# A change to a kernel

A Trainium2 kernel in Tile for eight cores. Each change is traced through the code before it is run; then its result is given, and at the end why.

## The inputs

From the reference program:

~~~python
D_MODEL = 2048
BATCH = 1
SEQ = 1024
DEPTH = 1
N_MIXERS = 2
EPS = 1e-6
CONV_WIDTH = 3
CONV_DIM = D_MODEL
GLA_HEADS = 4
GLA_KEY_DIM = D_MODEL // 2
GLA_VAL_DIM = D_MODEL
GLA_HEAD_K = GLA_KEY_DIM // GLA_HEADS
GLA_HEAD_V = GLA_VAL_DIM // GLA_HEADS
GLA_GATE_RANK = 16
GATE_LOGIT_NORMALIZER = 16.0
GLA_CHUNK = 64
GLA_IN_DIM = 2 * GLA_KEY_DIM + 2 * GLA_VAL_DIM + GLA_GATE_RANK
kernel_name = "hybrid_shortconv_gla_interleaved"
_drawn_inputs = setup_float32
def setup_float32(seed: int = 0) -> dict:
    key = jax.random.key(0)
    ks = jax.random.split(key, 16)
    nrm = lambda k, shape, s: jax.random.normal(k, shape, jnp.float32) * s
    return {
        "x": nrm(ks[0], (BATCH, SEQ, D_MODEL), 1.0),
        "norm0_w": 1.0 + nrm(ks[1], (D_MODEL,), 0.02),
        "conv0_w_in": nrm(ks[2], (D_MODEL, 4 * CONV_DIM), D_MODEL ** -0.5),
        "conv0_w_conv": nrm(ks[3], (CONV_DIM, CONV_WIDTH), CONV_WIDTH ** -0.5),
        "conv0_w_out": nrm(ks[4], (CONV_DIM, D_MODEL), CONV_DIM ** -0.5),
        "norm1_w": 1.0 + nrm(ks[5], (D_MODEL,), 0.02),
        "gla1_w_in": nrm(ks[6], (D_MODEL, GLA_IN_DIM), D_MODEL ** -0.5),
        "gla1_w_gk2": nrm(ks[7], (GLA_GATE_RANK, GLA_KEY_DIM), GLA_GATE_RANK ** -0.5),
        "gla1_b_gk2": nrm(ks[8], (GLA_KEY_DIM,), 0.01),
        "gla1_gn_w": 1.0 + nrm(ks[9], (GLA_HEAD_V,), 0.02),
        "gla1_w_out": nrm(ks[10], (GLA_VAL_DIM, D_MODEL), GLA_VAL_DIM ** -0.5),
        "norm_f_w": 1.0 + nrm(ks[11], (D_MODEL,), 0.02),
    }
def setup_float32(seed=0):
    import zlib
    import numpy as np
    out = dict(_drawn_inputs(seed))
    spreads = {}
    factors = {}
    for name, (base, spread) in spreads.items():
        noise = np.random.default_rng([zlib.crc32(name.encode()), seed]).standard_normal(out[name].shape)
        drawn = base * np.exp(spread * noise) if base else spread * noise
        out[name] = __import__('jax').numpy.asarray(drawn.astype(out[name].dtype))
    for name, factor in factors.items():
        out[name] = (out[name] * factor).astype(out[name].dtype)
    return out
def setup_inputs():
    return {k: jnp.asarray(v).astype(jnp.bfloat16) for k, v in setup_float32(0).items()}
~~~

## The kernel

This version passes the check below.

~~~python
import concourse.bass as bass
from concourse import mybir
F32 = mybir.dt.float32
BF16 = mybir.dt.bfloat16
ACT = mybir.ActivationFunctionType
ALU = mybir.AluOpType
AX = mybir.AxisListType
ENG = mybir.EngineType
R = 8
T = 1024
D = 2048
P = 128
KT = D // P
HT = 512
QT = 256
CW = D // R
NW = CW + 2
EPS = 1e-6
RG = [list(range(8))]
ORDER = (3, 1, 2, 0)
def input_shard_spec():
    eight = ("core_a", "core_b", "hbm")
    return {"conv0_w_out": (None, eight), "conv0_w_conv": (eight, None)}
def kernel(tc, ins, outs):
    nc = tc.nc
    x = ins["x"][0]
    w_in = ins["conv0_w_in"]
    w_out = ins["conv0_w_out"]
    w_conv = ins["conv0_w_conv"]
    n0 = ins["norm0_w"]
    nf = ins["norm_f_w"]
    out = outs[0][0]
    pid = nc.gpsimd.partition_id()
    with (
        tc.sbuf_pool(name="big", bufs=1) as big,
        tc.sbuf_pool(name="wk", bufs=2) as wk,
        tc.psum_pool(name="ps", bufs=8) as ps,
    ):
        n0_t = big.tile([P, KT], BF16, name="n0_t")
        n0_f = big.tile([P, KT], F32, name="n0_f")
        wc_t = big.tile([P, 2, 3], BF16, name="wc_t")
        wc_f = big.tile([P, 2, 3], F32, name="wc_f")
        nf_b = big.tile([P, CW], BF16, name="nf_b")
        xT = [big.tile([P, KT, HT], BF16, name=f"xT{h}") for h in range(2)]
        wt = big.tile([P, KT, 4, CW], BF16, name="wt")
        wo = big.tile([P, KT, CW], BF16, name="wo")
        x_own = big.tile([P, T // P, CW], BF16, name="x_own")
        ones = big.tile([P, P], F32, name="ones")
        warm = big.tile([P, HT], BF16, name="warm")
        eps_t = big.tile([P, 1], F32, name="eps_t")
        nc.vector.memset(warm[:], 0.0)
        nc.vector.memset(ones[:], 1.0 / D)
        nc.vector.memset(eps_t[:], EPS)
        with nc.allow_non_contiguous_dma(reason="small"):
            nc.scalar.dma_start(out=n0_t[:], in_=n0.rearrange("(k p) -> p k", p=P))
            nc.scalar.dma_start(out=wc_t[:], in_=w_conv.rearrange("(c p) w -> p c w", p=P))
        nc.vector.tensor_copy(n0_f[:], n0_t[:])
        nc.vector.tensor_copy(wc_f[:], wc_t[:])
        pieces = [(0, 1), (1, 1)] + [(k, 2) for k in range(2, KT, 2)]
        for k, n in pieces:
            nc.sync.dma_start_transpose(
                out=xT[0][:, k : k + n, :], in_=x[0:HT, k * P : (k + n) * P]
            )
            for g in range(4):
                nc.gpsimd.dma_start(
                    out=wt[:, k : k + n, g, :],
                    in_=w_in[k * P : (k + n) * P, bass.ds(pid * CW + g * D, CW)].rearrange(
                        "(k p) c -> p k c", p=P
                    ),
                )
            for j in range(k, k + n):
                nc.vector.tensor_scalar(
                    out=wt[:, j, :, :], in0=wt[:, j, :, :], scalar1=n0_f[:, j : j + 1],
                    scalar2=None, op0=ALU.mult,
                )
        for q in range(4):
            nc.sync.dma_start_transpose(
                out=xT[1][:, 4 * q : 4 * q + 4, :], in_=x[HT:T, q * 512 : (q + 1) * 512]
            )
        nc.gpsimd.dma_start(out=wo[:], in_=w_out.rearrange("(k p) c -> p k c", p=P))
        nc.gpsimd.dma_start(
            out=x_own[:], in_=x[:, bass.ds(pid * CW, CW)].rearrange("(t p) c -> p t c", p=P)
        )
        nc.gpsimd.dma_start(
            out=nf_b[:], in_=nf[bass.ds(pid * CW, CW)].unsqueeze(0).to_broadcast([P, CW])
        )
        PIECES = {"A": (0, HT, (0, 1)), "B1": (HT, QT, (0, 1)), "B2a": (HT + QT, QT, (0,)), "B2b": (HT + QT, QT, (1,))}
        y = {n: big.tile([P, len(c), t], BF16, name=f"y{n}") for n, (_, t, c) in PIECES.items()}
        ya = {n: big.tile([P, R, len(c), t], BF16, name=f"ya{n}") for n, (_, t, c) in PIECES.items()}
        FIN = [(0, 4), (4, 2), (6, 1), (7, 1)]
        snd = [big.tile([P, n, NW], BF16, name=f"snd{t}") for t, n in FIN]
        fin = [big.tile([P, R, n, NW], BF16, name=f"fin{t}") for t, n in FIN]
        cu = [big.tile([P, 2 + T], F32, name=f"cu{c}") for c in range(2)]
        for c in range(2):
            nc.vector.memset(cu[c][:, 0:2], 0.0)
        r_b = big.tile([P, T], F32, name="r_b")
        r2_b = big.tile([P, T], F32, name="r2_b")
        def warmup(n):
            pt = ps.tile([P, HT], F32, name="mm")
            for _ in range(n):
                nc.tensor.matmul(pt[:], lhsT=warm[:, 0:P], rhs=warm[:], start=True, stop=True)
        def squares(h):
            acc = wk.tile([P, HT], F32, name="acc")
            for k in range(KT):
                if k == 0:
                    nc.scalar.activation(acc[:], xT[h][:, k, :], ACT.Square)
                else:
                    sq = wk.tile([P, HT], F32, name="sq", bufs=2)
                    nc.scalar.activation(sq[:], xT[h][:, k, :], ACT.Square)
                    nc.vector.tensor_tensor(acc[:], acc[:], sq[:], op=ALU.add)
            return acc
        def stats(h, acc):
            st = ps.tile([P, HT], F32, name="mm")
            nc.tensor.matmul(st[:], lhsT=ones[:], rhs=acc[:], start=True, stop=True)
            s = slice(h * HT, (h + 1) * HT)
            nc.vector.tensor_scalar(r2_b[:, s], st[:], EPS, None, op0=ALU.add)
            nc.vector.reciprocal(r2_b[:, s], r2_b[:, s])
            nc.scalar.activation(r_b[:, s], r2_b[:, s], ACT.Sqrt)
        def mm_in(pt, g, c, t0, tn, ks):
            h, o = t0 // HT, t0 % HT
            for k in ks:
                nc.tensor.matmul(
                    pt[:, 0:tn], lhsT=wt[:, k, g, c * P : (c + 1) * P], rhs=xT[h][:, k, o : o + tn],
                    start=(k == 0), stop=(k == KT - 1),
                )
        def mix(pt, c, t0, tn, dst):
            rs, r2s = r_b[:, t0 : t0 + tn], r2_b[:, t0 : t0 + tn]
            def tmp(n):
                return wk.tile([P, HT], F32, name=n)[:, 0:tn]
            zr, szr, cr, v0, v1 = (tmp(n) for n in ("zr", "szr", "cr", "v0", "v1"))
            sz, v2, v3 = zr, v1, v1
            o = 2 + t0
            nc.vector.tensor_tensor(zr, pt[3][:, 0:tn], rs, op=ALU.mult)
            nc.scalar.activation(sz, zr, ACT.Silu)
            nc.gpsimd.tensor_tensor(szr, sz, rs, op=ALU.mult)
            nc.vector.tensor_tensor(cr, pt[1][:, 0:tn], r2s, op=ALU.mult)
            nc.vector.tensor_tensor(cu[c][:, o : o + tn], pt[2][:, 0:tn], cr, op=ALU.mult)
            nc.scalar.activation(v0, cu[c][:, o - 2 : o - 2 + tn], ACT.Copy, scale=wc_f[:, c, 0:1])
            nc.vector.scalar_tensor_tensor(
                v1, cu[c][:, o - 1 : o - 1 + tn], wc_f[:, c, 1:2], v0, op0=ALU.mult, op1=ALU.add
            )
            nc.vector.scalar_tensor_tensor(
                v2, cu[c][:, o : o + tn], wc_f[:, c, 2:3], v1, op0=ALU.mult, op1=ALU.add
            )
            nc.vector.tensor_tensor(v3, v2, szr, op=ALU.mult)
            for d, lo, n in dst:
                nc.vector.tensor_tensor(d, pt[0][:, lo : lo + n], v3[:, lo : lo + n], op=ALU.mult)
        def new():
            return ps.tile([P, HT], F32, name="mm")
        def group(c, t0, tn, dst):
            pt = {}
            for g in ORDER:
                pt[g] = new()
                mm_in(pt[g], g, c, t0, tn, range(KT))
            mix(pt, c, t0, tn, dst)
        def lhs_y(tt, k):
            r, c = k // 2, k % 2
            if tt < 4:
                return ya["A"][:, r, c, tt * P : (tt + 1) * P]
            if tt < 6:
                return ya["B1"][:, r, c, (tt - 4) * P : (tt - 3) * P]
            return ya["B2b" if c else "B2a"][:, r, 0, (tt - 6) * P : (tt - 5) * P]
        def mm_out(po, tt, ks, first, last):
            for i, k in enumerate(ks):
                nc.tensor.matmul(
                    po[:, 0:CW], lhsT=lhs_y(tt, k), rhs=wo[:, k, :],
                    start=(first and i == 0), stop=(last and i == len(ks) - 1),
                )
        def fin_of(tt):
            for i, (t, n) in enumerate(FIN):
                if t <= tt < t + n:
                    return i, tt - t
        def pre_norm(po, tt):
            i, j = fin_of(tt)
            s = snd[i]
            rs = wk.tile([P, CW], F32, name="rs")
            nc.vector.tensor_tensor(rs[:], po[:, 0:CW], x_own[:, tt, :], op=ALU.add)
            junk = wk.tile([P, CW], F32, name="junk")
            ssq = wk.tile([P, 1], F32, name="ssq")
            nc.scalar.activation(junk[:], rs[:], ACT.Square, accum_out=ssq[:])
            nc.vector.tensor_tensor(s[:, j, 0:CW], rs[:], nf_b[:], op=ALU.mult)
            nc.vector.tensor_copy(s[:, j, CW : CW + 1], ssq[:])
            nc.vector.tensor_tensor(s[:, j, CW + 1 : NW], ssq[:], s[:, j, CW : CW + 1], op=ALU.subtract)
        def finish(i):
            t0, n = FIN[i]
            for j in range(n):
                s1 = wk.tile([P, 1], F32, name="s1")
                nc.vector.tensor_reduce(s1[:], fin[i][:, :, j, CW:NW], axis=AX.XY, op=ALU.add)
                s2 = wk.tile([P, 1], F32, name="s2")
                nc.scalar.activation(s2[:], s1[:], ACT.Sqrt, scale=1.0 / D, bias=eps_t[:])
                s3 = wk.tile([P, 1], F32, name="s3")
                nc.vector.reciprocal(s3[:], s2[:])
                ob = wk.tile([P, R, CW], BF16, name="ob")
                nc.vector.tensor_scalar(ob[:], fin[i][:, :, j, 0:CW], s3[:], None, op0=ALU.mult)
                row = (t0 + j) * P
                nc.sync.dma_start(
                    out=out[row : row + P, :].rearrange("p (r c) -> p r c", r=R), in_=ob[:]
                )
        with (
            tc.manual_schedule(engines={ENG.PE}),
            tc.collective(
                replica_groups=RG,
                shared_outs=[t[:] for t in ya.values()] + [t[:] for t in fin],
                sems=len(PIECES) + len(FIN),
            ) as cc,
        ):
            sem_y = dict(zip(PIECES, cc.sems))
            sem_f = cc.sems[len(PIECES) :]
            def gather_y(n):
                inc = cc.remote_dma_broadcast_einops(
                    ya[n][:], y[n][:], remote_sem=sem_y[n], repeat="R p c t -> S p R c t"
                )
                cc.wait_inc(sem_y[n], inc, acquire=[ya[n][:]])
            def gather_f(i):
                inc = cc.remote_dma_broadcast_einops(
                    fin[i][:], snd[i][:], remote_sem=sem_f[i], repeat="R p t c -> S p R t c"
                )
                cc.wait_inc(sem_f[i], inc, acquire=[fin[i][:]])
            warmup(6)
            acc0 = squares(0)
            pt = {(g, c): new() for c in range(2) for g in ORDER if (g, c) != (0, 1)}
            for k in range(8):
                for (g, c), t in pt.items():
                    mm_in(t, g, c, 0, HT, [k])
            for i, ((g, c), t) in enumerate(pt.items()):
                mm_in(t, g, c, 0, HT, range(8, KT))
                if i == 0:
                    stats(0, acc0)
                if i == 3:
                    mix({g: pt[g, 0] for g in range(4)}, 0, 0, HT, [(y["A"][:, 0, :], 0, HT)])
            pt[0, 1] = new()
            mm_in(pt[0, 1], 0, 1, 0, HT, range(KT))
            mix({g: pt[g, 1] for g in range(4)}, 1, 0, HT, [(y["A"][:, 1, :], 0, HT)])
            gather_y("A")
            acc1 = squares(1)
            stats(1, acc1)
            group(0, HT, HT, [(y["B1"][:, 0, :], 0, QT), (y["B2a"][:, 0, :], QT, QT)])
            gather_y("B2a")
            for tt in range(4):
                po = new()
                mm_out(po, tt, range(KT), True, True)
                pre_norm(po, tt)
            gather_f(0)
            group(1, HT, QT, [(y["B1"][:, 1, :], 0, QT)])
            gather_y("B1")
            finish(0)
            group(1, HT + QT, QT, [(y["B2b"][:, 0, :], 0, QT)])
            gather_y("B2b")
            for tt in (4, 5):
                po = new()
                mm_out(po, tt, range(KT), True, True)
                pre_norm(po, tt)
            gather_f(1)
            p6, p7 = new(), new()
            mm_out(p6, 6, range(0, KT, 2), True, False)
            mm_out(p7, 7, range(0, KT, 2), True, False)
            mm_out(p6, 6, range(1, KT, 2), False, True)
            pre_norm(p6, 6)
            gather_f(2)
            mm_out(p7, 7, range(1, KT, 2), False, True)
            pre_norm(p7, 7)
            gather_f(3)
            for i in (1, 2, 3):
                finish(i)
~~~

## The check

Each version is built for the chip and then run in the instruction-level simulator with its race detector on. The run must end, and the outputs must be finite and agree with the reference within bounds. A version can fail by a data race, a semaphore race, a deadlock, NaN or inf, wrong values, a read of memory that it has not written, or a refusal by the build. The simulator fills memory that was never written with NaN and refuses most reads of bytes that still belong to an earlier tile. Tile gives a tile its slot at its first write; tiles of one tag take their slots in the order in which the code first writes them, while other ready work may be reordered; a deadlock over slots is found when the kernel is built.

## Change 1, to the kernel above

~~~diff
--- before.py
+++ after.py
@@ -1,5 +1,10 @@
 import concourse.bass as bass
-from concourse import mybir
+from concourse import bass_isa, mybir
+from concourse.libnrt import (
+    PhysicalAddress,
+    get_dma_mask_from_physical,
+    logical_to_physical_core_id,
+)
 F32 = mybir.dt.float32
 BF16 = mybir.dt.bfloat16
 ACT = mybir.ActivationFunctionType
@@ -36,7 +41,6 @@
         tc.sbuf_pool(name="wk", bufs=2) as wk,
         tc.psum_pool(name="ps", bufs=8) as ps,
     ):
-        n0_t = big.tile([P, KT], BF16, name="n0_t")
         n0_f = big.tile([P, KT], F32, name="n0_f")
         wc_t = big.tile([P, 2, 3], BF16, name="wc_t")
         wc_f = big.tile([P, 2, 3], F32, name="wc_f")
@@ -45,30 +49,25 @@
         wt = big.tile([P, KT, 4, CW], BF16, name="wt")
         wo = big.tile([P, KT, CW], BF16, name="wo")
         x_own = big.tile([P, T // P, CW], BF16, name="x_own")
-        ones = big.tile([P, P], F32, name="ones")
         warm = big.tile([P, HT], BF16, name="warm")
         eps_t = big.tile([P, 1], F32, name="eps_t")
         nc.vector.memset(warm[:], 0.0)
-        nc.vector.memset(ones[:], 1.0 / D)
         nc.vector.memset(eps_t[:], EPS)
-        with nc.allow_non_contiguous_dma(reason="small"):
-            nc.scalar.dma_start(out=n0_t[:], in_=n0.rearrange("(k p) -> p k", p=P))
-            nc.scalar.dma_start(out=wc_t[:], in_=w_conv.rearrange("(c p) w -> p c w", p=P))
-        nc.vector.tensor_copy(n0_f[:], n0_t[:])
-        nc.vector.tensor_copy(wc_f[:], wc_t[:])
+        n0_t = wk.tile([1, D], BF16, name="ob")
+        nc.scalar.dma_start(out=n0_t[:], in_=n0[:].unsqueeze(0))
+        one = big.tile([1, 1], BF16, name="one")
+        nc.vector.memset(one[:], 1.0)
+        w_g = w_in.rearrange("k (g c) -> k g c", g=4)
         pieces = [(0, 1), (1, 1)] + [(k, 2) for k in range(2, KT, 2)]
         for k, n in pieces:
             nc.sync.dma_start_transpose(
                 out=xT[0][:, k : k + n, :], in_=x[0:HT, k * P : (k + n) * P]
             )
-            for g in range(4):
+            for j in range(k, k + n):
                 nc.gpsimd.dma_start(
-                    out=wt[:, k : k + n, g, :],
-                    in_=w_in[k * P : (k + n) * P, bass.ds(pid * CW + g * D, CW)].rearrange(
-                        "(k p) c -> p k c", p=P
-                    ),
-                )
-            for j in range(k, k + n):
+                    out=wt[:, j, :, :],
+                    in_=w_g[j * P : (j + 1) * P, :, bass.ds(pid * CW, CW)],
+                )
                 nc.vector.tensor_scalar(
                     out=wt[:, j, :, :], in0=wt[:, j, :, :], scalar1=n0_f[:, j : j + 1],
                     scalar2=None, op0=ALU.mult,
@@ -77,6 +76,9 @@
             nc.sync.dma_start_transpose(
                 out=xT[1][:, 4 * q : 4 * q + 4, :], in_=x[HT:T, q * 512 : (q + 1) * 512]
             )
+        with nc.allow_non_contiguous_dma(reason="small"):
+            nc.sync.dma_start(out=wc_t[:], in_=w_conv.rearrange("(c p) w -> p c w", p=P))
+        nc.vector.tensor_copy(wc_f[:], wc_t[:])
         nc.gpsimd.dma_start(out=wo[:], in_=w_out.rearrange("(k p) c -> p k c", p=P))
         nc.gpsimd.dma_start(
             out=x_own[:], in_=x[:, bass.ds(pid * CW, CW)].rearrange("(t p) c -> p t c", p=P)
@@ -90,6 +92,8 @@
         FIN = [(0, 4), (4, 2), (6, 1), (7, 1)]
         snd = [big.tile([P, n, NW], BF16, name=f"snd{t}") for t, n in FIN]
         fin = [big.tile([P, R, n, NW], BF16, name=f"fin{t}") for t, n in FIN]
+        for f in fin:
+            nc.gpsimd.memset(f[:].rearrange("p r n c -> p (r n c)").bitcast(F32), 0.0)
         cu = [big.tile([P, 2 + T], F32, name=f"cu{c}") for c in range(2)]
         for c in range(2):
             nc.vector.memset(cu[c][:, 0:2], 0.0)
@@ -99,6 +103,12 @@
             pt = ps.tile([P, HT], F32, name="mm")
             for _ in range(n):
                 nc.tensor.matmul(pt[:], lhsT=warm[:, 0:P], rhs=warm[:], start=True, stop=True)
+            pn = ps.tile([P, HT], F32, name="mm")
+            for k in range(KT):
+                nc.tensor.matmul(
+                    pn[:, k : k + 1], lhsT=n0_t[:, k * P : (k + 1) * P], rhs=one[:], start=True, stop=True
+                )
+            nc.vector.tensor_copy(n0_f[:], pn[:, 0:KT])
         def squares(h):
             acc = wk.tile([P, HT], F32, name="acc")
             for k in range(KT):
@@ -110,10 +120,9 @@
                     nc.vector.tensor_tensor(acc[:], acc[:], sq[:], op=ALU.add)
             return acc
         def stats(h, acc):
-            st = ps.tile([P, HT], F32, name="mm")
-            nc.tensor.matmul(st[:], lhsT=ones[:], rhs=acc[:], start=True, stop=True)
             s = slice(h * HT, (h + 1) * HT)
-            nc.vector.tensor_scalar(r2_b[:, s], st[:], EPS, None, op0=ALU.add)
+            nc.gpsimd.partition_all_reduce(r2_b[:, s], acc[:], P, bass_isa.ReduceOp.add)
+            nc.vector.tensor_scalar(r2_b[:, s], r2_b[:, s], 1.0 / D, EPS, op0=ALU.mult, op1=ALU.add)
             nc.vector.reciprocal(r2_b[:, s], r2_b[:, s])
             nc.scalar.activation(r_b[:, s], r2_b[:, s], ACT.Sqrt)
         def mm_in(pt, g, c, t0, tn, ks):
@@ -212,10 +221,28 @@
                 )
                 cc.wait_inc(sem_y[n], inc, acquire=[ya[n][:]])
             def gather_f(i):
-                inc = cc.remote_dma_broadcast_einops(
-                    fin[i][:], snd[i][:], remote_sem=sem_f[i], repeat="R p t c -> S p R t c"
-                )
-                cc.wait_inc(sem_f[i], inc, acquire=[fin[i][:]])
+                for arm in tc.SwitchCoreId([ENG.Pool]):
+                    me = arm.logical % R
+                    root = logical_to_physical_core_id(arm.logical - me, arm.node_id_4, trn_type="TRN2")
+                    pa = PhysicalAddress.from_phys(root)
+                    mask = get_dma_mask_from_physical(arm.pa.phys, root)
+                    cc.remote_dma(
+                        fin[i][:, me, :, :], snd[i][:], remote_sem=sem_f[i],
+                        pid=pa.pnc, routing_id=pa.rid, dma_engine_mask=mask,
+                    )
+                    if me == 0:
+                        total = sum(
+                            bin(
+                                get_dma_mask_from_physical(
+                                    logical_to_physical_core_id(
+                                        arm.logical + q, arm.node_id_4, trn_type="TRN2"
+                                    ),
+                                    root,
+                                )
+                            ).count("1")
+                            for q in range(R)
+                        )
+                        cc.wait_inc(sem_f[i], total, acquire=[fin[i][:]])
             warmup(6)
             acc0 = squares(0)
             pt = {(g, c): new() for c in range(2) for g in ORDER if (g, c) != (0, 1)}
@@ -226,15 +253,18 @@
                 mm_in(t, g, c, 0, HT, range(8, KT))
                 if i == 0:
                     stats(0, acc0)
+                    acc1 = squares(1)
+                    stats(1, acc1)
                 if i == 3:
                     mix({g: pt[g, 0] for g in range(4)}, 0, 0, HT, [(y["A"][:, 0, :], 0, HT)])
             pt[0, 1] = new()
             mm_in(pt[0, 1], 0, 1, 0, HT, range(KT))
             mix({g: pt[g, 1] for g in range(4)}, 1, 0, HT, [(y["A"][:, 1, :], 0, HT)])
             gather_y("A")
-            acc1 = squares(1)
-            stats(1, acc1)
-            group(0, HT, HT, [(y["B1"][:, 0, :], 0, QT), (y["B2a"][:, 0, :], QT, QT)])
+            pt = {g: new() for g in ORDER}
+            for g in ORDER:
+                mm_in(pt[g], g, 0, HT, HT, range(KT))
+            mix(pt, 0, HT, HT, [(y["B1"][:, 0, :], 0, QT), (y["B2a"][:, 0, :], QT, QT)])
             gather_y("B2a")
             for tt in range(4):
                 po = new()
~~~

### Trace

1. The diff, hunk by hunk.
   - Imports: `bass_isa` and three routing helpers.
   - The `big` tile `n0_t` and `ones` are dropped. `n0_t` becomes a `[1, D]` BF16 tile of the `wk` tag `ob`. `one` `[1, 1]` is added.
   - `tensor_copy(n0_f[:], n0_t[:])` is removed from the top.
   - Weight loads: one DMA per row block `j` through the view `w_g`, replacing four per piece.
   - `wc_t` load and `wc_f` cast move after the transposes, on the sync queue.
   - Each `fin` tile gets a gpsimd memset through an F32 view.
   - `warmup` gains tile `pn` (tag `mm`), 16 matmuls into its columns 0..15, and `tensor_copy(n0_f[:], pn[:, 0:KT])`.
   - `stats`: the ones-matmul becomes `partition_all_reduce` on gpsimd.
   - `gather_f`: a broadcast becomes a per-core `remote_dma` to a root core, with the wait on the root only.
   - `squares(1)` and `stats(1, ...)` move earlier. `group(0, HT, ...)` is written out inline.

2. The tile `n0_t` under tag `ob`. Its bytes per partition are 2048 * 2 = 4096. `ob` in `finish` is `[P, R, CW]` = 8 * 256 * 2 = 4096 bytes, so the slot does not grow. `n0_t` is first written by the scalar-queue DMA, long before any `ob`. With `bufs=2`, the second `ob` to be written reuses its slot after the `pn` matmuls have read it. Those matmuls are early in PE order, so no slot cycle comes from here.

3. The transposing matmuls: `lhsT=n0_t[:, k * P : (k + 1) * P]` is `[1, 128]`, `rhs=one[:]` is `[1, 1]`, so the output is `[128, 1]` at `pn[:, k : k + 1]`. For k = 0, 7 and 15 the source columns are 0..127, 896..1023 and 1920..2047. Partition p of column k gets n0[k*128 + p], the same layout as the old `"(k p) -> p k"`. Each has `start=True`, which by the Trainium skill's PSUM page clears bits and not data over the bank, and nothing accumulates. Earlier columns keep their data, so the values put into `n0_f` are right.

4. Who writes `n0_f` before its first read? The reads stand in the pieces loop: `scalar1=n0_f[:, j : j + 1]`, for j = 0, then 1, then 2 and 3 together, up to 14 and 15. The loop is plain Python at the top of the kernel body. Before it the new code writes `warm`, `eps_t`, `n0_t` and `one`, and no line writes `n0_f`.
   - The old line `nc.vector.tensor_copy(n0_f[:], n0_t[:])` is a minus line with no counterpart before the loop.
   - The only remaining write is in `warmup`. That function is defined after the loop and is called once, at `warmup(6)`, inside the `with` block of the collective.

5. Could the scheduler place that copy ahead of the scalings? Dependencies are tracked in the order in which code issues accesses. The 16 `tensor_scalar` reads are issued first, and the `tensor_copy` into `n0_f` is issued later. That pair is a write after a read, so the copy is held behind the reads. Reordering ready work cannot turn it into a producer. `tc.manual_schedule(engines={ENG.PE})` fixes PE order only and opens after the loop.
   - At j = 0 the scaling of `wt[:, 0, :, :]` therefore takes a scalar from bytes that no instruction has written.
   - The tile has not even had its first write, at which it would get a slot.
   - This closes as a failure on every schedule. If the read ran all the same, NaN would enter `wt` and every in-projection.

6. The weight view. `w_in` is 2048 x 8192, and `"k (g c) -> k g c"` with g = 4 gives c = 2048. At j = 2, `w_g[256:384, :, pid*256 : +256]` is `[128, 4, 256]` and matches `wt[:, 2, :, :]`. Column g*2048 + pid*256 is the old `pid * CW + g * D`. The same bytes arrive.

7. `wc_f` in its later place: the load and cast come before `mix` in code order, and `mix` is the only reader. The order read then write that step 4 met does not recur here.

8. The `fin` memsets: per-partition elements are 8 * n * 258 = 8256, 4128, 2064 and 2064, all even, so the F32 view is whole. These are SBUF tiles, which gpsimd may write. They are issued before the collective opens. Whether its entry orders a peer's write behind the local memset is in lines not printed.

9. `stats`: `acc[:]` and `r2_b[:, s]` are F32 SBUF `[128, 512]`, so gpsimd touches no PSUM. The sum is then scaled by 1/D and EPS is added, as the 1/D matrix and the add did. With `acc` at two buffers, `acc0` and `acc1` both fit.

10. PSUM tags: `warmup` takes two `mm` tiles and the next seven make nine, so one reuses the bank of `pt`. That bank is free after the six warm matmuls. `st` is gone, so nothing else competes before `pt[0, 1]`.

11. `gather_f`: each core sends to `fin[i][:, me, :, :]` on its root, shaped `[P, n, 258]` like `snd[i]`. The root waits for a total summed over q = 0..7 from the mask bit counts. Cores with `me` other than 0 issue no wait and their `finish` reads the zeros of the memset: finite, but not the output. Which cores' outputs are compared, and what increment each mask bit gives, is not printed. Any fault here comes long after j = 0.

12. Weighing. The scaling loop reads `n0_f` before its only write, `tensor_copy(n0_f[:], pn[:, 0:KT])` in `warmup`. This is certain and is met at the first scaling. The root-only gather is a possible later fault on other cores. The forecast is a read of never-written memory on `n0_f`. A slot-order complaint by the build over the same read is the nearest alternative, and NaN is the next.

Verdict before the run: it reads memory that it has not written, or goes out of bounds (chance of passing: 3 in 100).

### Result

The version read memory that it had not written, or went out of bounds.

~~~text
concourse.bass_interp.WorkerFailure: Worker process crashed during simulation: 1 (exit code 1), 2 (exit code 1), 3 (exit code 1), 4 (exit code 1), 5 (exit code 1), 6 (exit code 1), 7 (exit code 1), 8 (exit code 1)
Worker 1 raised RuntimeError: Attempt to read data for sbuf tensor n0_f_105 (id: 6) accessed memory that's uninitialized
(The other workers' errors are in this exception's `raised`, and on stderr.)
~~~

## Trying a fix

Step 4 found this: `n0_f_105` in worker 1's message is the `n0_f` tile, scaled from in the pieces loop and first written in `warmup`. The 16 matmuls and their copy must precede that loop; `n0_t` and `one` are written just above it.

~~~diff
--- before.py
+++ after.py
@@ -58,4 +58,10 @@
         one = big.tile([1, 1], BF16, name="one")
         nc.vector.memset(one[:], 1.0)
+        pn = ps.tile([P, HT], F32, name="mm")
+        for k in range(KT):
+            nc.tensor.matmul(
+                pn[:, k : k + 1], lhsT=n0_t[:, k * P : (k + 1) * P], rhs=one[:], start=True, stop=True
+            )
+        nc.vector.tensor_copy(n0_f[:], pn[:, 0:KT])
         w_g = w_in.rearrange("k (g c) -> k g c", g=4)
         pieces = [(0, 1), (1, 1)] + [(k, 2) for k in range(2, KT, 2)]
@@ -104,10 +110,4 @@
             for _ in range(n):
                 nc.tensor.matmul(pt[:], lhsT=warm[:, 0:P], rhs=warm[:], start=True, stop=True)
-            pn = ps.tile([P, HT], F32, name="mm")
-            for k in range(KT):
-                nc.tensor.matmul(
-                    pn[:, k : k + 1], lhsT=n0_t[:, k * P : (k + 1) * P], rhs=one[:], start=True, stop=True
-                )
-            nc.vector.tensor_copy(n0_f[:], pn[:, 0:KT])
         def squares(h):
             acc = wk.tile([P, HT], F32, name="acc")
~~~

Each scaling now reads `n0_f` after its copy, so Tile makes it wait. `pn`, the warm tile and seven accumulators still make nine `mm` tiles over eight buffers; the ninth takes the slot of `pn`, freed by the copy. SBUF does not grow. The main remaining risk is the root-only gather: seven cores finish from zeros, which fails if their outputs are compared. The entry of the collective must also order the `fin` memsets before peer writes. Chance of passing: 73 in 100.

The patched version passed the check.

The pass confirms that filling `n0_f` before the pieces loop cures the fault; the patched version was not run on a chip. Every scaling now waits for the 16 matmuls and their copy. The patch gives up the place of those matmuls in `warmup`, under the manual PE schedule; defining and calling the whole of `warmup` before the loop would also put the write of `n0_f` ahead of its reads. The root-only gather and the `fin` memsets passed along with it, but no run tested either alone.

## Why change 1 failed

Tile tracks dependencies in the order in which code issues accesses, so a write issued after a read is held behind it and cannot feed it. The rule rests on the code's issue order and the message. In the original kernel `nc.vector.tensor_copy(n0_f[:], n0_t[:])` stood before the loop and protected the scalings. A chip would be harmed too: by the code, `wt` would be scaled by whatever bytes lay there instead of the norm weights.

The trace in hindsight. Step 4 decided it, and step 5 rightly held that no reordering could help. The order of the memsets against peers' writes (step 8), and which cores' outputs count and what a mask bit adds (step 11), rested on what is not printed. The root-only gather that step 11 raised stands unchanged in the patched version, so this check accepts it; its pass settles nothing about a chip.

To carry over. When the write that fills a tile is moved into a helper, compare the line where the helper is called, not where it is defined, with the first line that issues a read of that tile.
